# A change to a kernel

A Trainium2 kernel in Tile. Each change is traced through the code before it is run; then its result is given, and at the end why.

## The inputs

From the reference program:

~~~python
D_MODEL = 2048
BATCH = 1
SEQ = 512
DEPTH = 1
N_MIXERS = 4
PLE_DIM = 256
EPS = 1e-6
BLOCK = 128
SWA_HEADS = 32
SWA_KV_HEADS = 4
SWA_HEAD_DIM = 64
SWA_GROUP = SWA_HEADS // SWA_KV_HEADS
SWA_WIDTH = SWA_HEADS * SWA_HEAD_DIM
SWA_KV_WIDTH = SWA_KV_HEADS * SWA_HEAD_DIM
WINDOW = 128
REL_BUCKETS = 32
REL_MAX_DIST = 128
CONV_WIDTH = D_MODEL
CONV_TAPS = 3
SSM_WIDTH = D_MODEL
SSM_GROUP = 16
SSM_STATE = 64
SSM_GROUPS = SSM_WIDTH // SSM_GROUP
DT_MIN = 1e-3
DT_MAX = 1e-1
FOX_HEADS = 32
FOX_HEAD_DIM = 64
FOX_WIDTH = FOX_HEADS * FOX_HEAD_DIM
kernel_name = 'hybrid_swa_conv_s5_fox_trunk'
~~~

The reference program's inputs, by name, type and shape:

~~~text
x: float32 [1, 512, 2048]
p: float32 [1, 1, 512, 256]
norm_g: float32 [1, 2048]
final_g: float32 [2048]
rel_bias: float32 [32, 32]
swa_w_in: float32 [1, 2048, 4608]
swa_w_out: float32 [1, 2048, 2048]
swa_sinks: float32 [1, 32]
conv_w_in: float32 [0, 2048, 8192]
conv_kernel: float32 [0, 3, 2048]
conv_w_out: float32 [0, 2048, 2048]
ssm_w_in: float32 [0, 2048, 4096]
ssm_lam_re: float32 [0, 128, 64]
ssm_lam_im: float32 [0, 128, 64]
ssm_log_dt: float32 [0, 128]
ssm_b_re: float32 [0, 128, 64, 16]
ssm_b_im: float32 [0, 128, 64, 16]
ssm_c_re: float32 [0, 128, 16, 64]
ssm_c_im: float32 [0, 128, 16, 64]
ssm_d: float32 [0, 2048]
ssm_w_glu: float32 [0, 2048, 4096]
ssm_b_glu: float32 [0, 4096]
ssm_w_out: float32 [0, 2048, 2048]
fox_w_in: float32 [0, 2048, 8192]
fox_w_fg: float32 [0, 2048, 32]
fox_b_fg: float32 [0, 32]
fox_w_out: float32 [0, 2048, 2048]
ple_proj: float32 [1, 256, 2048]
ple_norm: float32 [1, 2048]
ple_gate: float32 [1, 2048, 2048]
~~~

## The kernel

This version passes the check below. Parts that the changes do not touch are left out, as marked.

~~~python
from contextlib import ExitStack
from functools import partial as partial_of
import numpy as np
import concourse.bass as bass
import concourse.tile as tile
from concourse import mybir
from concourse.masks import make_identity
from concourse._compat import with_exitstack
F32 = mybir.dt.float32
F32R = mybir.dt.float32r
AF = mybir.ActivationFunctionType
ALU = mybir.AluOpType
AX = mybir.AxisListType
PSUM = bass.MemoryType.PSUM
D = 2048
S = 512
P = 128
KC = D // P
NB = S // P
# ... lines 20 to 24 left out
HB = P // 2
QB = P // GROUP
# ... lines 27 to 31 left out
PLE = 256
# ... lines 33 to 46 left out
def trunk_kernel(ctx: ExitStack, tc: tile.TileContext, a: dict):
# ... lines 48 to 54 left out
    others = {"s": banks_s.enter_context(tc.tile_pool(name="psum_s", bufs=2, space=PSUM))}
# ... lines 56 to 59 left out
    acts = pool("acts", bufs=KC // 2)
    mid = ExitStack()
    more = mid.enter_context(tc.tile_pool(name="more", bufs=KC // 2))
    def quarter(name):
        return whole.tile([P, 4, S], F32, tag="quarter", name=name)
    def bank(name, tag):
        return others.get(tag, psum).tile([P, 512], F32, tag=tag, name=name)
    WE = 1024
    class Weights:
        def __init__(self):
            self.srcs, self.raw, self.made, self.open = [], [], [], []
        def add(self, src):
            self.srcs.append(src)
        def load(self, upto):
            for i in range(len(self.raw), upto):
                self.raw.append(wpool.tile([P, WE], F32, tag="wraw", name=f"wraw{i}"))
# ... lines 76 to 83 left out
        def low(self):
            lo, raw, hi = self.open.pop(0)
# ... lines 86 to 90 left out
    def mm3(ps, sh, sl, mh, ml, first, last, more=False):
        nc.tensor.matmul(ps, sh, mh, start=first, stop=False, skip_group_check=more)
        nc.tensor.matmul(ps, sh, ml, start=False, stop=False, skip_group_check=more)
        nc.tensor.matmul(ps, sl, mh, start=False, stop=last, skip_group_check=more)
# ... lines 95 to 108 left out
    for _ in range(WARM):
# ... lines 110 to 116 left out
    def run(gen):
        for _ in gen:
            pass
    def rsqrt_mean(out, ssq, n, nm):
        w = out.shape[-1]
        ms = const.tile([P, w], F32, name=f"ms_{nm}")
        rt = const.tile([P, w], F32, name=f"rt_{nm}")
        y = const.tile([P, w], F32, name=f"y_{nm}")
        t = const.tile([P, w], F32, name=f"t_{nm}")
        nc.vector.tensor_scalar(ms, ssq, 1.0 / n, EPS, op0=ALU.mult, op1=ALU.add)
        nc.scalar.activation(rt, ms, AF.Sqrt)
        yield
        nc.vector.reciprocal(y, rt)
        nc.vector.tensor_mul(t, y, y)
        nc.vector.tensor_mul(t, t, ms)
        nc.vector.tensor_scalar(t, t, -0.5, 1.5, op0=ALU.mult, op1=ALU.add)
        nc.vector.tensor_mul(out, y, t)
    kinds, upto = [], {"q": 2, "g": 0}
    for kind in "qq" + "qqqqggg" * (KVH - 1) + "ggggggg":
        kinds.append((kind, upto[kind]))
        upto[kind] += 1
    for kind, c in kinds:
        for n in range(2):
            W.add(a["w_gate_in" if kind == "g" else "w_q"][c][:, n * WE : (n + 1) * WE])
    for k in range(KC):
# ... lines 142 to 150 left out
        room = acts if k < KC // 2 else more
# ... lines 152 to 209 left out
    def make_q(n, e, lo):
# ... lines 211 to 215 left out
        src = raw_q[kv, b // 2][:, :, b % 2 * P : b % 2 * P + P].rearrange("p u (g q) -> p g u q", q=QB)
        at = q.rearrange("p g (u e) q -> p g u e q", e=2)
# ... lines 218 to 275 left out
    U, T, PT, O, gates, biases = {}, {}, {}, {}, {}, {}
# ... lines 277 to 289 left out
        src = diffs["all"][:, (n - 1) * S : n * S]
# ... lines 291 to 343 left out
    def biased(i):
# ... lines 345 to 348 left out
        seen, pr = views(i)
        if g < 2:
            out = pr[:, :, :n]
            for u in range(2):
                at = (2 - g) * HB - (s + u) * QB
                nc.vector.tensor_add(out[:, u], s_ps[:, u, :n], bias[:, at : at + n])
            nc.vector.tensor_add(out, s_ps[:, :, n : 2 * n], out)
        else:
            fold = HB if odd or s else 2 * QB
            w = t.shape[-1]
            at = 1 + s * QB
# ... lines 360 to 367 left out
    SM = {}
    def exps(i):
        seen, sm = views(i)[0], SM[i]
# ... lines 371 to 379 left out
    def turn(i):
        pr = views(i)[1]
        T.pop(i)
        pt = PT[i] = bank(f"pt{i}", "t")[:, :256]
        for u in range(2):
            nc.tensor.transpose(pt[:, u * P : (u + 1) * P], pr[:, u, :], ident)
# ... lines 386 to 389 left out
    def low(i):
# ... lines 391 to 394 left out
        if g >= 2:
# ... lines 396 to 399 left out
            sign = -1 if g % 2 else 1
            for low in range(2):
                nc.gpsimd.affine_select(
                    out=cols(own[places[g % 2 ^ low]]), in_=cols(r[here, low].bitcast(F32)),
                    pattern=[[sign * QB, 2], [0, GROUP], [sign, QB]], compare_op=ALU.is_ge, fill=0.0,
                    base=sign * s * QB - g % 2, channel_multiplier=-sign,
                )
        PT[i] = (r, own)
    def weigh(i):
        kv, j, g, s = where(i)
        n, b = divmod(g, 2)
        r, own = PT.pop(i)
        if j == 0:
            U[kv] = apool.tile([P, 4, S], F32, tag="u", name=f"u{kv}", bufs=2)
        if j % 2 == 0:
            O[kv] = bank(f"o{i}", "o").rearrange("p (g u e q) -> p g u e q", u=4, e=2, q=QB)
# ... lines 416 to 418 left out
        for low in range(2):
            nc.tensor.matmul(out, first, r[:, low], start=low == 0, stop=own is None and low == 1)
        if own is not None:
# ... lines 422 to 426 left out
    def cross(i):
        kv, j, g, s = where(i)
        if s:
            tmp = TMP[i] = apool.tile([P, 4, 4, QB], F32, tag="tmp", name=f"tmp{i}", bufs=1)
            for e, (o, x) in enumerate(sides):
                nc.scalar.copy(tmp[o], O[kv][x, :, :, e, :])
    def merge(i):
        kv, j, g, s = where(i)
        if s:
            tmp, ops = TMP.pop(i), O[kv]
            dst = U[kv][:, :, g * HB : (g + 1) * HB].rearrange("p u (g q) -> p g u q", q=QB)
            for e, (o, x) in enumerate(sides):
                nc.vector.tensor_add(dst[o], ops[o, :, :, e, :], tmp[o])
        if j == STEPS - 1:
            for c in range(4 * kv, 4 * kv + 4):
                weighed.add(c)
                if c in open_gates:
                    due.append(c)
    weighed, open_gates, due = set(), set(), []
    ah, al = {}, {}
    def gate_value():
        c = due.pop(0)
        src = gates[c // 4][:, c % 4, :]
# ... lines 450 to 452 left out
    def evac_gate(c, ps):
        if c % 4 == 0:
            gates[c // 4] = quarter(f"gate{c // 4}")
        g = gates[c // 4][:, c % 4, :]
        nc.vector.tensor_mul(g, ps, rb)
        nc.scalar.activation(ps, g, AF.Tanh, scale=0.5)
        def rest():
            nc.vector.scalar_tensor_tensor(out=g, in0=ps, scalar=1.0, in1=g, op0=ALU.add, op1=ALU.mult)
            open_gates.add(c)
            if c in weighed:
                due.append(c)
        fill.append((None, rest))
    fill = []
# ... lines 466 to 479 stand in the diff
        t = tc.dram_tile([P, WE], F32, name=nm)
        copies.append((t, first))
        adds.append((t, more))
        return t
    def small_sum(of, q, first, more):
        for i in range(2):
            small[of, q, i] = sum_of(first(i), more(i), f"small_{of}_{q}_{i}")
    def large_sum(nm, p, only=range(2)):
        for jj in only:
            for m in range(4):
                first = {7: (1, 2), 5: (1, 1)}.get(p)
                summed[nm, p, jj, m] = sum_of(
                    block(nm, *first, jj, m) if first else summed[nm, 7 if p == 6 else 6, jj, m],
# ... lines 493 to 498 stand in the diff
    small_sum(2, 6, lambda i: small[2, 7, i], lambda i: small_piece(0, 0, i))
    large_sum("w_out", 6)
    small_sum(2, 4, lambda i: small[2, 6, i], lambda i: small_piece(1, 0, i))
# ... lines 502 to 524 stand in the diff
            self.specs, self.base, self.made, self.grown, self.due = [], {}, {}, {}, []
            self.first4, self.last4 = 0, 0
        def add(self, kind, srcs, key=None):
            self.specs.append((kind, srcs, key))
        def _prepare(self, i):
            kind, src, key = self.specs[i]
            if kind == "grow":
                t = self.grown[key]
                nc.gpsimd.dma_start(t, src, accum_op=ALU.add)
            else:
                if kind == "seed":
                    t = self.grown[key] = rooms[0].tile([P, WE], F32, tag="grown", name=f"grown{i}", bufs=8)
                elif FIRST_RING <= i < LAST_RING:
# ... lines 538 to 540 left out
                nc.sync.dma_start(t.rearrange("p (k c) -> p k c", k=2) if kind == "proj" else t, src)
            self.base[i] = t
        def _split(self, i):
            raw = self.base.pop(i)
# ... lines 545 to 549 left out
            nc.scalar.copy(hi, raw)
            nc.vector.tensor_sub(lo, raw, hi.bitcast(F32))
            self.made[i] = tuple([t[:, :512], t[:, 512:]] for t in (hi, lo))
        def split_last(self, k, hi, lo):
            i = len(self.specs) - 8 + k
            raw = self.base.pop(i)
            nc.scalar.copy(hi, raw)
            nc.vector.tensor_sub(lo, raw, hi.bitcast(F32))
            self.made[i] = tuple([t[:, :512], t[:, 512:]] for t in (hi, lo))
        done = 0
        def ahead(self, i):
            last = len(self.specs) - 9
            for n in range(max(i, 0), min(i + REACH, last) + 1):
                kind = self.specs[n][0]
                if n in self.base or n < self.done or kind == "grow":
                    continue
                if FIRST_RING <= n < LAST_RING:
# ... lines 567 to 573 stand in the diff
                self.done += 1
        def get(self, i):
            self.ahead(i)
            kind, _, key = self.specs[i]
# ... lines 578 to 591 stand in the diff
            self.nm, self.made = nm, {}
        def forms(self):
            v = lambda r, c: gates[2 + c][:, :, 256 + r * P : 256 + (r + 1) * P]
            v11, v12, v21, v22 = v(0, 0), v(0, 1), v(1, 0), v(1, 1)
            for q in ORDER_IN:
                src, sub = {
                    1: (v11, None), 7: (v11, (v21, v11)), 6: (v11, (v22, v11)), 2: (v12, None),
                    5: (v21, (v21, v22)), 4: (v22, None), 3: (v12, (v12, v11)),
# ... lines 600 to 602 left out
                fh = acts.tile([P, 4, P], F32R, tag="ah", name=f"ih{q}")
                fl = acts.tile([P, 4, P], F32R, tag="al", name=f"il{q}")
                if q == 1:
                    nc.scalar.mul(fh, src, -1.0)
                    nc.vector.scalar_tensor_tensor(
                        out=fl, in0=src, scalar=-1.0, in1=fh.bitcast(F32), op0=ALU.mult, op1=ALU.subtract
                    )
                else:
                    nc.scalar.copy(fh, src)
# ... lines 612 to 621 stand in the diff
                5: (t5, (v21, v22)), 4: (v22, None), 3: (t, (v12, t)),
# ... lines 623 to 629 stand in the diff
                    out=fl, in0=src, scalar=-1.0, in1=fh.bitcast(F32), op0=ALU.mult, op1=ALU.subtract
                )
            else:
                nc.scalar.copy(fh, src)
                nc.vector.tensor_sub(fl, src, fh.bitcast(F32))
            ahead[q] = fh, fl
            yield
    inside = Inside("w_out")
    SHARED = [(3, 0, 0), (3, 0, 1), "n", (3, 0, 2), "n", "n", (3, 0, 3), "n", (3, 1, 0), "n", "n", (3, 1, 1), "n", "n", (3, 1, 2), (3, 1, 3)]
    SHARED += ["n"] * (14 - SHARED.count("n"))
    OUT = [(p, jj, m) for p in (1, 7) for jj in range(2) for m in range(4)]
    for n in (15, 14):
        OUT.insert(n, "m")
    for p, between in ((6, "01111011"), (5, "11101110")):
        for n in range(8):
            OUT.append((p, n // 4, n % 4))
# ... lines 646 to 652 stand in the diff
            smalls = [(q, i) for q in ORDER_IN for i in range(2)]
            for step in OUT:
                if step == "m":
                    q, i = smalls.pop(0)
                    raw = {1: (0, 0), 2: (1, 0), 3: (1, 1)}.get(q)
                    B.add("one", small_piece(*raw, i) if raw else small[2, q, i])
                    continue
                if step == "n":
                    q, i = parts.pop(0)
                    raw = {1: (0, 0), 2: (1, 0), 3: (1, 1)}.get(q)
                    B.add("one", large_piece(*raw, i) if raw else small[4, q, i])
                    continue
                p, jj, m = step
                if (nm, p) in SUMS:
                    src = summed[nm, p, jj, m]
                else:
                    src = block(nm, *{1: (1, 1), 2: (2, 1), 3: (2, 2), 6: (1, 1)}[p], jj, m)
# ... lines 670 to 698 stand in the diff
        def steps(self, p):
            self.made[p] = []
            for h in range(2):
                a11, a21 = self.q[h][:, :, :256], self.q[h][:, :, 256:]
                a12, a22 = self.q[2 + h][:, :, :256], self.q[2 + h][:, :, 256:]
                if self.nm == "o":
                    src, sub = {
                        1: (a11, None), 7: (a11, (a21, a11)), 2: (a12, None), 6: (a11, (a22, a11)),
                        5: (a21, (a21, a22)), 3: (a12, (a12, a11)), 4: (a22, None),
# ... lines 708 to 714 stand in the diff
                    nc.vector.tensor_sub(src, *sub)
                    yield
                for n in range(2):
                    v = src[:, 2 * n : 2 * n + 2]
                    fh = acts.tile([P, 2, 256], F32R, tag="ah", name=f"fh{self.nm}{p}_{h}{n}")
                    fl = acts.tile([P, 2, 256], F32R, tag="al", name=f"fl{self.nm}{p}_{h}{n}")
                    if p == 1:
                        nc.scalar.mul(fh, v, -1.0)
                        nc.vector.scalar_tensor_tensor(
                            out=fl, in0=v, scalar=-1.0, in1=fh.bitcast(F32), op0=ALU.mult, op1=ALU.subtract
                        )
                    else:
                        nc.scalar.copy(fh, v)
                        nc.vector.tensor_sub(fl, v, fh.bitcast(F32))
                    self.made[p].append((fh, fl))
                    yield
    out_forms = Forms(gates, "o")
    first_form = out_forms.steps(1)
    def projections():
        for m, (kind, c) in enumerate(kinds):
            ps = bank(f"{kind}ps{c}", "p")
            for k in range(KC):
                if m == len(kinds) - 1 and k % 8 == 0:
                    B.ahead(k // 8 - 2)
                if m == len(kinds) - 1 and k in (2, 5, 12, 14):
                    next(first_form, None)
                wh, wl = W.made[2 * m + k // 8]
                mm3(ps, wh[:, k % 8, :], wl[:, k % 8, :], xh[k], xl[k], k == 0, k == KC - 1)
                if k == KC - 1:
                    if kind == "q":
# ... lines 745 to 747 left out
                yield
    proj = projections()
# ... lines 750 to 757 left out
    at = 0
    def ksteps(n):
        nonlocal at
        for _ in range(n):
            while len(W.made) <= min(at // 8, len(W.srcs) - 1):
                W.split()
            at += 1
            next(proj)
    def splits(ahead):
        return len(W.made) <= min(at // 8 + ahead, len(W.srcs) - 1)
    for n in range(2 * 2):
        while splits(2):
            W.split()
        ksteps(8)
        for v in range(SUM_START // 4):
            sum_weights(n * (SUM_START // 4) + v)
# ... lines 774 to 782 left out
    for i in range(blocks + 3):
# ... lines 784 to 792 left out
        while W.open:
            W.low()
        if 2 <= i < blocks + 2:
            turn(i - 2)
# ... lines 797 to 825 left out
        todo = left // (blocks + 2 - i) if i < blocks + 2 else 0
        left -= todo
        ksteps(todo)
        if i < blocks:
            for n in range(i * SUM_REST // blocks, (i + 1) * SUM_REST // blocks):
                sum_weights(SUM_START + n)
    while W.open:
        W.low()
    for _ in proj:
        pass
    while fill:
        fill.pop(0)[1]()
    while due:
# ... lines 839 to 842 left out
    late = pool("late", reuse_waits="tile")
    rooms.append(late)
    spare = late.tile([P, 2 * WE], F32R, name="spare")
    rooms.append(spare)
    B.first4, B.last4 = FOURTH
    x1 = [late.tile([P, NB, 512], F32, name=f"x1_{j}") for j in range(4)]
    fg = late.tile([P, D], F32, name="fg")
    pTh = late.tile([P, 2, S], F32R, name="pTh")
    pTl = late.tile([P, 2, S], F32R, name="pTl")
    ssq2 = const.tile([P, NB, 4], F32, name="ssq2")
    ssq3 = const.tile([P, NB, 5], F32, name="ssq3")
    chain = {}
# ... lines 855 to 883 stand in the diff
        nc.gpsimd.dma_start(
            x1[j][:, 2:], a["x"].rearrange("(t p) d -> p t d", p=P)[:, 2:, j * 512 : (j + 1) * 512], accum_op=ALU.add
        )
    def partial(nm):
        return late.tile([P, 2, 2, 512], F32, tag="partial", name=nm, bufs=2)
    def squares(t, j):
        junk = late.tile([P, 512], F32, tag="junk", name=f"junk{j}_{t}", bufs=3)
        nc.scalar.activation(junk, x1[j][:, t, :], AF.Square, accum_out=ssq2[:, t, j : j + 1])
    hT = {}
    VECTOR_TURNS = {(6, 0), (7, 0)}
    def turn(kp, th, tag):
        g = kp // 2
        if g not in hT:
            hT[g] = quarter(f"hT{g}")
        tp = bank(f"tp{kp}_{th}", tag)
        for n in range(2):
            k = 2 * kp + n
            for tb in range(2):
                src = x1[k // 4][:, 2 * th + tb, (k % 4) * P : (k % 4 + 1) * P]
                nc.tensor.transpose(tp[:, (2 * n + tb) * P : (2 * n + tb + 1) * P], src, ident)
        for n in range(2):
            k = 2 * kp + n
            out, src = hT[g][:, k % 4, th * 256 : th * 256 + 256], tp[:, n * 256 : n * 256 + 256]
            if (kp, th) in VECTOR_TURNS:
                nc.vector.tensor_scalar_mul(out, src, pn[:, k : k + 1])
# ... lines 909 to 915 stand in the diff
            1: [(c11, -1)], 2: [(c11, 1)], 7: [(c22, 1), (c21, -1)], 6: [(c21, -1)], 5: [(c22, 1)], 3: [(c12, 1)],
            4: [(c21, 1)],
        }[p]
        for (j, t), sign in whither:
            xt = x1[j][:, t, :]
            if p == 7:
                nc.scalar.mul(xt, ps, float(sign))
            elif sign > 0:
# ... lines 924 to 928 left out
    def part(p, jj):
        ps = banks(p, jj, "o")
        f = out_forms.made[p]
        first = p not in (6, 5, 3)
        for m in range(4):
            fh, fl = f[m]
            bh, bl = B.get(at)
            for kk in range(2):
                k = 2 * m + kk
                for tb in range(2):
                    mm3(ps[tb], fh[:, kk, blk(tb)], fl[:, kk, blk(tb)], bh[kk], bl[kk], first and k == 0, k == 7, not first)
            if m == 3:
                posts = [partial_of(add_y, p, jj, tb, ps[tb]) for tb in range(2)]
                if p == 1:
                    held[p, jj] = posts
# ... lines 944 to 954 stand in the diff
            for i in range(2):
                bh, bl = B.get(at)
                fh, fl = forms[q]
                for kk in range(2):
# ... lines 959 to 972 stand in the diff
                nc.vector.tensor_add(xt, ps, xt)
            else:
                nc.vector.tensor_sub(xt, xt, ps)
            if q in (2, 5, 3, 4):
                squares(t, j)
    def turns_of(*v):
        for kp, th, tag in v:
            turn(kp, th, tag)
# ... lines 981 to 987 stand in the diff
        (5, 1, 1): [inner_forms], (5, 1, 2): [inner_forms], (5, 1, 3): [inner_forms], (3, 0, 0): [inner_forms],
        (3, 0, 1): [partial_of(turn, 0, 0, "o")],
        (3, 0, 3): [inner_forms, partial_of(turn, 1, 0, "o")], 4: [inner_forms], 6: [inner_forms],
        (3, 1, 0): [partial_of(turn, 2, 0, "o")],
        (3, 1, 1): [partial_of(turn, 3, 0, "o")],
        7: [partial_of(turn, 4, 0, "s")], 8: [partial_of(turn, 5, 0, "s"), ple_first],
        9: [partial_of(turn, 4, 1, "o"), ple_first], 10: [partial_of(turn, 6, 0, "p"), partial_of(turn, 7, 0, "p")],
        11: [partial_of(turn, 5, 1, "o"), ple_first],
        12: [partial_of(turn, 6, 1, "o"), ple_first], 13: [partial_of(turn, 7, 1, "o")],
    }
    extra[7, 0, 2] = extra[7, 1, 0] = [smalls]
    extra[6, 0, 0] = [partial_of(add_x, 0), partial_of(add_x, 1)]
    extra[6, 0, 1] = [partial_of(add_x, 2), partial_of(add_x, 3)]
    order = ExitStack()
    order.enter_context(
        tc.manual_schedule(
# ... lines 1004 to 1011 stand in the diff
            order.close()
        if step == "n":
            next(inner)
            step, p = seen, None
            seen += 1
        elif step == "m":
            next(inner2)
            step, p = ("m", seen2), None
            seen2 += 1
            if seen2 % 2 == 0:
                next(smalls, None)
        else:
            p, jj, m = step
            if m == 0:
                made[p, jj] = part(p, jj)
                later.extend(held.pop(waiting.get((p, jj)), ()))
            next(made[p, jj], None)
        for _ in range(len(later) if step in (8, 9) else -(-len(later) // 2)):
            later.pop(0)()
        later.extend(coming)
        coming.clear()
        if step in x_at:
            load_x(x_at[step])
        if p in ahead and (p != 5 or seen2 >= 10):
            next(ahead[p], None)
            if (jj, m) == (1, 3):
# ... lines 1038 to 1045 stand in the diff
    pT = wpool.tile([P, WE], F32, tag="wraw", name="pT").rearrange("p (k t) -> p k t", k=2)
    nc.sync.dma_start(pT, a["pT"])
    nc.scalar.copy(pTh, pT)
# ... lines 1049 to 1055 stand in the diff
    def gated(t, j, zin, z, e_ps, c=slice(0, 512)):
        n = done[t]
        done[t] += 1
        xt = x1[j][:, t, c]
        nc.scalar.activation(z, zin, AF.Sigmoid, scale=rstd2[:, t : t + 1])
        yield
        nc.vector.tensor_mul(z, e_ps[:, c], z)
        nc.vector.tensor_add(xt, xt, z)
        yield
# ... lines 1065 to 1070 left out
    def gain(j):
        return fg[:, j * 512 : (j + 1) * 512]
# ... lines 1073 to 1075 left out
        queue.dma_start(a["out"][t * P : (t + 1) * P, j * 512 : (j + 1) * 512], x1[j][:, t, :])
    def row(t, j, yn):
        xt = x1[j][:, t, :]
        nc.vector.scalar_tensor_tensor(out=xt, in0=xt, scalar=yn, in1=gain(j), op0=ALU.mult, op1=ALU.mult)
    def written():
        ctx.enter_context(
            tc.manual_schedule(
                engines={getattr(mybir.EngineType, v) for v in ("PE", "SP", "DVE", "Activation", "Pool")}
# ... lines 1084 to 1101 stand in the diff
                nc.vector.tensor_add(v7, ps[tb], v7)
                zs.append((2 + tb, 2 + jj, v7, v7))
            else:
                zs.append((tb, 2 + jj, ps[tb], late.tile([P, 512], F32, tag="junk", name=f"z{jj}_{tb}", bufs=3)))
        return [gated(*z, e[z[0]]) for z in zs]
    def gate_later(*v):
        zs = gate(*v)
        if zs:
# ... lines 1110 to 1116 stand in the diff
            return
        if k % 2:
# ... lines 1119 to 1155 stand in the diff
        for n, v in enumerate(less or ()):
            nc.tensor.matmul(ps[:, c], minus, v, start=n == 0, stop=False)
        for k in range(8):
            fh, fl = f[k // 2]
            bh, bl = B.made[at_ple[4, jj] + k // 2]
            mm3(ps[:, c], fh[:, k % 2, blk(tb)], fl[:, k % 2, blk(tb)], bh[k % 2][:, c], bl[k % 2][:, c], k == 0 and not less, k == 7)
        e_ps = embed(2 + tb, w[jj], e_tag, c)
        z = s2[:, jj, tb, c]
        def opened():
            if less:
                return gated(2 + tb, jj, ps[:, c], z, e_ps, c)
            nc.vector.tensor_sub(z, ps[:, c], z)
            return gated(2 + tb, jj, z, z, e_ps, c)
        return opened
    two = gate(3, 1, ps, e)
    for g in two:
        next(g)
    minus = late.tile([P, P], F32R, name="minus")
    less = [late.tile([P, 256], F32R, name=f"less{n}") for n in range(2)]
    nc.scalar.mul(minus, ident, -1.0)
    nc.scalar.copy(less[0], s2[:, 1, 1, 256:])
    nc.vector.tensor_sub(less[1], s2[:, 1, 1, 256:], less[0].bitcast(F32))
    for g in two:
        next(g)
    split_last(7)
    for g in two:
        run(g)
    yn2 = const.tile([P, 3], F32, name="yn2")
    ssum = const.tile([P, 3], F32, name="ssum")
    nc.vector.tensor_reduce(ssum[:, :2], ssq3[:, :2, :4], axis=AX.X, op=ALU.add)
    root = rsqrt_mean(yn2[:, :2], ssum[:, :2], D, "r3")
    next(root)
    g = block(0, 0, "s", "o")()
    run(root)
    next(g)
# ... lines 1191 to 1193 left out
    next(g)
    run(g)
# ... lines 1196 to 1198 left out
    g = block(1, 0, "s", "t")()
    next(g)
    for j in (2, 3):
        by_gain(2, j)
    next(g)
    run(g)
    for j in (2, 3):
        by_gain(3, j)
    nc.vector.tensor_reduce(ssum[:, 2:], ssq3[:, 2, :4], axis=AX.X, op=ALU.add)
    root = rsqrt_mean(yn2[:, 2:], ssum[:, 2:], D, "r4")
    next(root)
    g = block(0, 1, "p", "o")()
    run(root)
    next(g)
# ... lines 1213 to 1215 left out
    for j in (2, 3):
        nc.scalar.mul(x1[j][:, 2, :], x1[j][:, 2, :], yn2[:, 2:])
# ... lines 1218 to 1220 left out
    base, ms, rt, im, ys, nw, yn = (const.tile([P, 1], F32, name=f"{v}_3") for v in ("base", "ms", "rt", "im", "ys", "nw", "yn"))
# ... lines 1222 to 1299 left out
~~~

## The check

Each version is built for the chip and then run in the instruction-level simulator with its race detector on. The run must end, and the outputs must be finite and agree with the reference within bounds. A version can fail by a data race, a semaphore race, a deadlock, NaN or inf, wrong values, a read of memory that it has not written, or a refusal by the build. The simulator fills memory that was never written with NaN and refuses most reads of bytes that still belong to an earlier tile. Tile gives a tile its slot at its first write; tiles of one tag take their slots in the order in which the code first writes them, while other ready work may be reordered; a deadlock over slots is found when the kernel is built. The race detector takes semaphore waits and drains, with what follows from them, as order. Queue order serves between TensorE's matmuls and transposes, except in the row-tile case below; on another engine it does not order a compute instruction's write after an earlier compute instruction's read, whatever the distance. It also counts as data races, when nothing orders them, two engines on one PSUM bank and 32-partition quadrant, reads included; two matmuls from different row tiles of one tiling mode into one bank and quadrant; and two Pool instructions in which different Q7 cores both read or both write the same 16 partitions, the cores being counted from each operand's start partition. A wait on an engine's compute instruction covers its earlier compute instructions. Most reads of SBUF or PSUM bytes last written under another tensor's name are refused, padding included.

## Change 1, to the kernel above

~~~diff
--- before.py
+++ after.py
@@ -466,14 +466,16 @@
     def blk(t):
         return slice(t * P, (t + 1) * P)
     rooms = []
-    ORDER_OUT, ORDER_PLE = (1, 7, 2, 6, 5, 3, 4), (2, 7, 1, 6, 5, 3, 4)
+    ORDER_PLE = (1, 7, 6, 5, 3, 4)
     summed, copies, adds = {}, [], []
     def block(nm, r, c, jj, m):
         return a[nm][2 * (c - 1) + jj, 4 * (r - 1) + m]
     SUMS = [("w_out", 7), ("w_out", 5), ("w_out", 6), ("ple_gate", 7), ("ple_gate", 5)]
     small = {}
-    def small_piece(kh, jj, i):
-        return block("w_out", 2, 1, jj, 2 * kh + i)
+    def small_piece(kh, jj, i, nm="w_out"):
+        return block(nm, 2, 1, jj, 2 * kh + i)
+    def gate_piece(*v):
+        return small_piece(*v, "ple_gate")
     def large_piece(kh, jj, i):
         return summed["w_out", 4, jj, 2 * kh + i]
     def sum_of(first, more, nm):
@@ -493,6 +495,7 @@
                     block(nm, *{7: (2, 2), 5: (1, 2), 6: (1, 1), 4: (2, 1)}[p], jj, m),
                     f"{nm}_{p}_{jj}_{m}",
                 )
+    large_sum("ple_gate", 5, (0,))
     small_sum(2, 7, lambda i: small_piece(0, 1, i), lambda i: small_piece(1, 1, i))
     small_sum(2, 5, lambda i: small_piece(0, 0, i), lambda i: small_piece(0, 1, i))
     large_sum("w_out", 7)
@@ -502,23 +505,36 @@
     large_sum("w_out", 5)
     large_sum("w_out", 4)
     large_sum("ple_gate", 7, (0,))
+    small_sum("g", 7, lambda i: gate_piece(0, 1, i), lambda i: gate_piece(1, 1, i))
+    small_sum("g", 5, lambda i: gate_piece(0, 0, i), lambda i: gate_piece(0, 1, i))
     small_sum(4, 7, lambda i: large_piece(1, 1, i), lambda i: large_piece(0, 1, i))
     for i in range(2):
         small[4, 5, i] = large_piece(0, 1, i)
         copies.append(None)
         adds.append((small[4, 5, i], large_piece(0, 0, i)))
+    small_sum("g", 6, lambda i: small["g", 7, i], lambda i: gate_piece(0, 0, i))
     large_sum("ple_gate", 7, (1,))
     small_sum(4, 6, lambda i: small[4, 7, i], lambda i: large_piece(0, 0, i))
-    large_sum("ple_gate", 5, (0,))
+    small_sum("g", 4, lambda i: small["g", 6, i], lambda i: gate_piece(1, 0, i))
+    for n in range(2):
+        copies.append(None)
+        adds.append(None)
     small_sum(4, 4, lambda i: small[4, 6, i], lambda i: large_piece(1, 0, i))
+    LATE_SUMS = len(copies)
     large_sum("ple_gate", 5, (1,))
-    SUM_START = 8
+    late_sums = [(c, v) for c, v in zip(copies[LATE_SUMS:], adds[LATE_SUMS:])]
+    del copies[LATE_SUMS:], adds[LATE_SUMS:]
+    SUM_START = 16
     SUM_REST = 2 * len(copies) + 6 - SUM_START
+    def late_copy(n):
+        nc.sync.dma_start(*late_sums[n][0])
+    def late_add(n):
+        nc.gpsimd.dma_start(*late_sums[n][1], accum_op=ALU.add, max_dma_last_dim=8192)
     def sum_weights(i):
         if i % 2 == 0 and i // 2 < len(copies):
             if copies[i // 2]:
                 nc.sync.dma_start(*copies[i // 2])
-        elif i % 2 == 1 and 0 <= i // 2 - 3 < len(adds):
+        elif i % 2 == 1 and 0 <= i // 2 - 3 < len(adds) and adds[i // 2 - 3]:
             nc.gpsimd.dma_start(*adds[i // 2 - 3], accum_op=ALU.add, max_dma_last_dim=8192)
     class Pieces:
         def __init__(self):
@@ -567,7 +583,9 @@
                     sooner = len(rooms) > 0
                 else:
                     sooner = kind == "seed" and n <= i + 6
-                if sooner or n <= i + 3:
+                    if n >= LAST_RING and kind != "seed":
+                        sooner = n <= i + AHEAD and sum(self.specs[v][0] in ("one", "proj") for v in self.base) < 3
+                if sooner or (n <= i + 3 and n < LAST_RING):
                     self._prepare(n)
             while self.done <= min(i + (3 if self.first4 <= i < self.last4 - 2 else 2), last):
                 self._split(self.done)
@@ -578,14 +596,13 @@
             if kind in ("seed", "grow"):
                 n = next((n for n in range(i + 1, len(self.specs)) if self.specs[n][2] == key), None)
                 if n is not None:
-                    self.due.append((i + 6, partial_of(self._prepare, n)))
+                    self.due.append((i + (6 if self.specs[i][0] == "seed" else GROW), partial_of(self._prepare, n)))
             while self.due and self.due[0][0] <= i:
                 self.due.pop(0)[1]()
             return self.made.pop(i)
     B = Pieces()
-    FIRST_RING, LAST_RING, REACH = 4, 68, 9
+    FIRST_RING, LAST_RING, REACH, AHEAD, GROW = 4, 68, 9, 7, 12
     FOURTH = 6, 68
-    FINAL_G = 6
     ORDER_IN = (1, 7, 6, 2, 5, 4, 3)
     class Inside:
         def __init__(self, nm):
@@ -612,10 +629,10 @@
                     nc.vector.tensor_sub(fl, src, fh.bitcast(F32))
                 self.made[q] = fh, fl
                 yield
-    def small_forms(ahead):
-        v = lambda r, c: gates[2 + c][:, :, r * P : (r + 1) * P]
+    def small_forms(ahead, of, temps, room):
+        v = lambda r, c: of[2 + c][:, :, r * P : (r + 1) * P]
         v11, v12, v21, v22 = v(0, 0), v(0, 1), v(1, 0), v(1, 1)
-        t, t5 = (fg[:, n * 512 : (n + 1) * 512].rearrange("p (k t) -> p k t", k=4) for n in range(2))
+        t, t5 = (temps[:, n * 512 : (n + 1) * 512].rearrange("p (k t) -> p k t", k=4) for n in range(2))
         for n, q in enumerate(ORDER_IN):
             src, sub = {
                 1: (v11, None), 7: (t, (v21, v11)), 6: (t, (v22, t)), 2: (v12, None),
@@ -623,7 +640,7 @@
             }[q]
             if sub:
                 nc.vector.tensor_sub(src, *sub)
-            fh, fl = (w[:, n % 2].rearrange("p (k t) -> p k t", k=4) for w in (pTh, pTl))
+            fh, fl = room(n)
             if q == 1:
                 nc.scalar.mul(fh, src, -1.0)
                 nc.vector.scalar_tensor_tensor(
@@ -646,7 +663,17 @@
             if between[n] == "1":
                 OUT.append("m")
     OUT += SHARED
-    def add_stage(nm, order):
+    PLE = [(1, n // 4, n % 4) for n in range(8)]
+    for n in range(8):
+        PLE.append((7, n // 4, n % 4))
+        if n in (5, 6):
+            PLE.append("m")
+    for n in range(8):
+        PLE += [(6, n // 4, n % 4), "m"]
+    PLE += [(5, 0, 0), "m", (5, 0, 1), "m", (5, 0, 2), ("e", 1, 0), (5, 0, 3), "m", (5, 1, 0), "m"]
+    PLE += [(5, 1, 1), ("e", 1, 1), (5, 1, 2), ("e", 5, 0), (5, 1, 3), ("e", 5, 1)]
+    PLE += [(3, 0, m) for m in range(4)] + [("e", 3, 0)] + [(3, 1, m) for m in range(4)] + [("e", 3, 1)]
+    def add_stage(nm):
         at = {}
         if nm == inside.nm:
             parts = [(q, i) for q in ORDER_IN for i in range(2)]
@@ -670,29 +697,32 @@
                 B.add("one", src)
             return
         def add_embeds(p, jj):
-            if nm == "ple_gate" and p in (1, 5, 3, 4):
-                j = jj + 2 * (p in (5, 3))
-                B.add("proj", a["ple_proj"].rearrange("(k p) d -> p k d", p=P)[:, :, j * 512 : (j + 1) * 512])
-        for p in order:
-            for jj in range(2):
-                if nm == "ple_gate" and (p, jj) == (4, 0):
-                    for v in range(2):
-                        at["e", v] = len(B.specs)
-                        add_embeds(p, v)
+            j = jj + 2 * (p in (5, 3))
+            B.add("proj", a["ple_proj"].rearrange("(k p) d -> p k d", p=P)[:, :, j * 512 : (j + 1) * 512])
+        smalls = [(q, i) for q in ORDER_IN for i in range(2)]
+        for step in PLE + [("e", 4, 0), ("e", 4, 1)] + [(4, n // 4, n % 4) for n in range(8)]:
+            if step == "m":
+                q, i = smalls.pop(0)
+                raw = {1: (0, 0), 2: (1, 0), 3: (1, 1)}.get(q)
+                B.add("one", gate_piece(*raw, i) if raw else small["g", q, i])
+                continue
+            if step[0] == "e":
+                at[step] = len(B.specs)
+                add_embeds(*step[1:])
+                continue
+            p, jj, m = step
+            if m == 0:
                 at[p, jj] = len(B.specs)
-                for m in range(4):
-                    if (nm, p) in SUMS:
-                        src = summed[nm, p, jj, m]
-                    else:
-                        src = block(nm, *{1: (1, 1), 2: (2, 1), 3: (2, 2), 6: (1, 1), 4: (2, 1)}[p], jj, m)
-                    growing = 7, 6, 4
-                    kind = "seed" if p == growing[0] else "grow" if p in growing else "one"
-                    B.add(kind, src, (nm, jj, m) if p in growing else None)
-                if p != 4:
-                    add_embeds(p, jj)
+            if (nm, p) in SUMS:
+                src = summed[nm, p, jj, m]
+            else:
+                src = block(nm, *{1: (1, 1), 3: (2, 2), 6: (1, 1), 4: (2, 1)}[p], jj, m)
+            growing = 7, 6, 4
+            kind = "seed" if p == growing[0] else "grow" if p in growing else "one"
+            B.add(kind, src, (nm, jj, m) if p in growing else None)
         return at
-    add_stage(inside.nm, ORDER_OUT)
-    at_ple = add_stage("ple_gate", ORDER_PLE)
+    add_stage(inside.nm)
+    at_ple = add_stage("ple_gate")
     class Forms:
         def __init__(self, quarters, nm):
             self.q, self.nm, self.made = quarters, nm, {}
@@ -708,7 +738,7 @@
                     }[p]
                 else:
                     src, sub = {
-                        2: (a12, None), 7: (a21, (a21, a11)), 1: (a11, None), 6: (a21, (a22, a21)),
+                        7: (a21, (a21, a11)), 1: (a11, None), 6: (a21, (a22, a21)),
                         5: (a11, (a11, a21)), 3: (a12, (a12, a21)), 4: (a22, None),
                     }[p]
                 if sub:
@@ -855,29 +885,23 @@
     def banks(p, jj, nm):
         if p in (6, 5, 3):
             return chain[jj]
-        tag = ("to" if p == 7 or (nm, p) == ("o", 2) else "sp")[jj]
+        tag = ("to" if p == 7 else "sp")[jj]
         ps = [bank(f"{nm}{p}_{jj}_{tb}", tag) for tb in range(2)]
         if p == 1:
             chain[jj] = ps
         return ps
     later = []
-    def some_later(parts):
-        for _ in range(-(-len(later) // parts)):
-            later.pop(0)()
-    def unit(p, jj, at, forms, todo):
-        ps = banks(p, jj, forms.nm)
-        f = forms.made[p]
+    def unit(p, jj, ps):
+        f = ple_forms.made[p]
         first = p not in (6, 5, 3)
         for m in range(4):
-            bh, bl = B.get(at[p, jj] + m)
+            bh, bl = B.get(at)
             for kk in range(2):
                 k = 2 * m + kk
                 fh, fl = f[m]
                 for tb in range(2):
                     mm3(ps[tb], fh[:, kk, blk(tb)], fl[:, kk, blk(tb)], bh[kk], bl[kk], first and k == 0, k == 7, not first)
-            some_later(4 - m)
-            todo()
-        return ps
+            yield
     def load_x(j):
         nc.sync.dma_start(x1[j][:, :2], a["x"].rearrange("(t p) d -> p t d", p=P)[:, :2, j * 512 : (j + 1) * 512])
     def add_x(j):
@@ -909,7 +933,7 @@
             else:
                 nc.scalar.mul(out, src, pn[:, k : k + 1])
     ple_forms = Forms(hT, "g")
-    ple_first = ple_forms.steps(2)
+    ple_first = ple_forms.steps(1)
     def add_y(p, jj, tb, ps):
         c11, c12, c21, c22 = ((2 * v + jj, 2 * u + tb) for u in range(2) for v in range(2))
         whither = {
@@ -944,11 +968,11 @@
                 else:
                     coming.extend(posts)
             yield
-    def inner_part(p, forms, tags):
+    def inner_part(p, forms, tags, put):
         x = None
         for q in ORDER_IN:
             if q in (1, 7, 2, 4):
-                ps = bank(f"o{p}_{q}", tags[q])
+                ps = bank(f"i{p}_{q}", tags[q])
                 x = ps if q == 1 else x
             else:
                 ps = x
@@ -959,14 +983,14 @@
                     k = 2 * i + kk
                     mm3(ps, fh[:, k], fl[:, k], bh[kk], bl[kk], q in (1, 7, 2, 4) and k == 0, k == 3, q in (6, 5, 3))
                 if i == 1:
-                    coming.append(partial_of(add_in, p, q, ps))
+                    coming.append(partial_of(put, p, q, ps))
                 yield
+    WHITHER = {
+        1: [((0, 0), -1)], 2: [((0, 0), 1)], 7: [((1, 1), 1), ((1, 0), -1)], 6: [((1, 0), -1)],
+        5: [((1, 1), 1)], 3: [((0, 1), 1)], 4: [((1, 0), 1)],
+    }
     def add_in(p, q, ps):
-        whither = {
-            1: [((0, 0), -1)], 2: [((0, 0), 1)], 7: [((1, 1), 1), ((1, 0), -1)], 6: [((1, 0), -1)],
-            5: [((1, 1), 1)], 3: [((0, 1), 1)], 4: [((1, 0), 1)],
-        }[q]
-        for (r, c), sign in whither:
+        for (r, c), sign in WHITHER[q]:
             j, t = c, (2 if p == 4 else 0) + r
             xt = x1[j][:, t, :]
             if sign > 0:
@@ -981,7 +1005,9 @@
     x_at = {(1, 1, 2): 0, (7, 0, 2): 1, (6, 1, 1): 2, (6, 1, 3): 3}
     waiting = {(7, 0): (1, 0), (6, 0): (1, 1)}
     small_made = {}
-    smalls = small_forms(small_made)
+    smalls = small_forms(
+        small_made, gates, fg, lambda n: (w[:, n % 2].rearrange("p (k t) -> p k t", k=4) for w in (pTh, pTl))
+    )
     held, coming = {}, []
     inner_forms = inside.forms()
     extra = {
@@ -1004,8 +1030,8 @@
             engines={getattr(mybir.EngineType, v) for v in ("PE", "SP", "Pool", "DVE", "Activation")}
         )
     )
-    made, inner, seen = {}, inner_part(4, inside.made, {1: "t", 4: "t", 7: "o", 2: "o"}), 0
-    inner2, seen2 = inner_part(2, small_made, {1: "t", 7: "t", 2: "o", 4: "o"}), 0
+    made, inner, seen = {}, inner_part(4, inside.made, {1: "t", 4: "t", 7: "o", 2: "o"}, add_in), 0
+    inner2, seen2 = inner_part(2, small_made, {1: "t", 7: "t", 2: "o", 4: "o"}, add_in), 0
     ahead = {p: out_forms.steps(n) for p, n in zip((1, 7, 6, 5), (7, 6, 5, 3))}
     for at, step in enumerate(OUT):
         if at == 20:
@@ -1038,8 +1064,6 @@
                 run(ahead[p])
         for f in extra.get(step, ()):
             next(f, None) if hasattr(f, "send") else f()
-        if step == FINAL_G:
-            nc.sync.dma_start(fg, a["final_g"].partition_broadcast(P))
     run(ple_first)
     rstd2 = const.tile([P, NB], F32, name="rstd2")
     ss2 = const.tile([P, NB], F32, name="ss2")
@@ -1049,7 +1073,7 @@
     nc.vector.tensor_sub(pTl, pT, pTh.bitcast(F32))
     done = {t: 0 for t in range(NB)}
     def embed(t, w, tag, c=slice(0, 512)):
-        e_ps = bank(f"e{t}_{done[t]}", tag)
+        e_ps = bank(f"e{t}_{at}_{c.start}", tag)
         for k in range(2):
             mm3(e_ps[:, c], pTh[:, k, blk(t)], pTl[:, k, blk(t)], w[0][k][:, c], w[1][k][:, c], k == 0, k == 1)
         return e_ps
@@ -1084,18 +1108,26 @@
             )
         )
     s2, s7 = partial("s2"), partial("s7")
+    c11 = fg.rearrange("p (j t c) -> p j t c", j=2, t=2)
+    temps = late.tile([P, 2 * 512], F32, name="temps")
+    def put_in(p, q, ps):
+        for (r, c), sign in WHITHER[q]:
+            v = c11[:, c, r]
+            if sign > 0:
+                nc.vector.tensor_add(v, ps, v)
+            else:
+                nc.vector.tensor_sub(v, v, ps)
     turns = [(kp, 1) for kp in range(4)]
     def gate(p, jj, ps, e):
         zs = []
         for tb in range(2):
             v2, v7 = s2[:, jj, tb], s7[:, jj, tb]
-            if p == 2:
-                nc.scalar.copy(v2, ps[tb])
-            elif p == 7:
+            if p == 7:
                 nc.scalar.copy(v7, ps[tb])
+            elif p == 1 and not e:
+                nc.scalar.mul(c11[:, jj, tb], ps[tb], -1.0)
             elif p == 1:
-                nc.vector.tensor_sub(v2, v2, ps[tb])
-                zs.append((tb, jj, v2, v2))
+                zs.append((tb, jj, c11[:, jj, tb], c11[:, jj, tb]))
             elif p == 6:
                 nc.vector.tensor_add(v2, ps[tb], v7)
             elif p == 5:
@@ -1110,7 +1142,7 @@
             z, y = zs
             later[:0] = [lambda: (next(z), next(y)), lambda: next(z), lambda: next(y), lambda: (run(z), run(y))]
     rooms4 = {}
-    early = {(6, 1, 2): 0, (5, 0, 2): 1, (5, 0, 3): 2, (5, 1, 2): 3, (5, 1, 3): 4, (3, 0, 3): 5, (3, 1, 2): 6}
+    early = {(5, 1, 1): 0, (5, 1, 2): 1, (5, 1, 3): 2, (3, 0, 0): 3, (3, 0, 2): 4, (3, 1, 0): 5, (3, 1, 2): 6}
     def split_last(k):
         if k == 0:
             B.split_last(k, spare[:, :WE], spare[:, WE:])
@@ -1119,37 +1151,66 @@
             rooms4[(k - 1) // 2] = quarter(f"last{k}").rearrange("p k t -> p (k t)").bitcast(F32R)
         lo = late.tile([P, WE], F32R, tag="grown", name=f"low{k}", bufs=8)
         B.split_last(k, rooms4[(k - 1) // 2][:, (k - 1) % 2 * WE : ((k - 1) % 2 + 1) * WE], lo)
-    for n, p in enumerate(ORDER_PLE[:-1]):
-        nxt = ple_forms.steps(ORDER_PLE[n + 1])
-        if n == 1:
+    FINAL_G = 3, 1, 0
+    gate_made = {}
+    gate_smalls = small_forms(
+        gate_made, hT, temps,
+        lambda n: (acts.tile([P, 4, P], F32R, tag=f"a{v}", name=f"g{v}{n}") for v in "hl"),
+    )
+    inner = inner_part("g", gate_made, {1: "t", 7: "t", 2: "o", 4: "o"}, put_in)
+    E_TAGS = {(1, 0): "o", (1, 1): "t", (5, 0): "o", (5, 1): "t", (3, 0): "o", (3, 1): "t"}
+    psums, made, seen = {}, {}, 0
+    for at, step in enumerate(PLE, len(OUT)):
+        if step == (7, 0, 0):
             written()
-        for jj in range(2):
-            calls = iter(range(4))
-            def todo():
-                k = early.get((p, jj, next(calls)))
-                if turns:
-                    turn(*turns.pop(0), "t")
-                    if not turns:
-                        nc.vector.tensor_reduce(ss2, ssq2, axis=AX.X, op=ALU.add)
-                        run(rsqrt_mean(rstd2, ss2, D, "r2"))
-                    return
+        if step == "m":
+            next(inner)
+            seen += 1
+            if seen % 2 == 0:
+                next(gate_smalls, None)
+        elif step[0] == "e":
+            while later:
+                later.pop(0)()
+            p, jj = step[1:]
+            w = B.get(at)
+            e = {t: embed(t, w, E_TAGS[p, jj]) for t in ((2, 3) if p == 5 else (0, 1))}
+            if (p, jj) != (3, 1):
+                later.insert(0, partial_of(gate_later, p, jj, psums[p, jj], e))
+        else:
+            p, jj, m = step
+            if m == 0:
+                psums[p, jj] = banks(p, jj, "g")
+                made[p, jj] = unit(p, jj, psums[p, jj])
+                if jj == 0:
+                    nxt = ple_forms.steps(ORDER_PLE[ORDER_PLE.index(p) + 1])
+            next(made[p, jj])
+            for _ in range(-(-len(later) // 2)):
+                later.pop(0)()
+            if turns:
+                turn(*turns.pop(0), "t")
+                if not turns:
+                    nc.vector.tensor_reduce(ss2, ssq2, axis=AX.X, op=ALU.add)
+                    run(rsqrt_mean(rstd2, ss2, D, "r2"))
+            else:
                 next(nxt, None)
-                if p == 2:
+                if p == 1:
                     next(nxt, None)
-                if k is not None:
-                    split_last(k)
-            ps = unit(p, jj, at_ple, ple_forms, todo)
-            e = {}
-            if p in (1, 5, 3):
-                w = B.get(at_ple[p, jj] + 4)
-                for t in (0, 1) if p in (1, 3) else (2, 3):
-                    e[t] = embed(t, w, "to"[jj])
-            if (p, jj) != (3, 1):
-                later.insert(0, partial_of(gate_later, p, jj, ps, e))
-        run(nxt)
+                if step in early:
+                    split_last(early[step])
+            if m == 3 and p in (1, 7, 6):
+                later.insert(0, partial_of(gate_later, p, jj, psums[p, jj], {}))
+            if (jj, m) == (1, 3):
+                run(nxt)
+            if step in ((7, 0, 2), (7, 1, 0)):
+                next(gate_smalls)
+            if step == FINAL_G:
+                nc.sync.dma_start(fg, a["final_g"].partition_broadcast(P))
+        later.extend(coming)
+        coming.clear()
     while later:
         later.pop(0)()
-    w = [B.get(at_ple["e", jj]) for jj in range(2)]
+    ps = psums[3, 1]
+    w = [B.get(at_ple["e", 4, jj]) for jj in range(2)]
     f = ple_forms.made[4]
     def block(jj, tb, tag, e_tag, c=slice(0, 512), less=None):
         ps = bank(f"last{jj}_{tb}_{c.start}", tag)
~~~

### Trace

1. The diff, in order:
 - `ORDER_PLE` drops 2. `gate_piece` reads B21 of `ple_gate`.
 - The weight-sum list is reordered. It gains `small["g", 7/5/6/4]` and two `None` pairs. `LATE_SUMS` cuts off its tail into `late_sums`, with helpers `late_copy` and `late_add`. `SUM_START` goes from 8 to 16.
 - `Pieces.ahead` gets a limit of three unsplit pieces past `LAST_RING`, and grow pieces come due at `GROW` = 12.
 - `small_forms` takes its source, its temporaries and its room as arguments.
 - A `PLE` step list replaces the nested loops. `add_stage` builds specs from it.
 - `Forms` drops 2. `banks` and `unit` change, `ple_first` makes form 1, and `inner_part` takes `put`.
 - `final_g` is loaded at step (3, 1, 0). `embed` is renamed by `at`.
 - `c11` is a view of `fg`. `temps` is a new 4 KiB tile per partition. `put_in` and the `PLE` loop on PSUM tags s, p, t, o are new, and `gate` is changed.

2. Are the sums chained in a legal order? `copies[n]` goes out at call 2n and `adds[n]` at call 2n+7, so a copy that reads sum m needs n at least m+4. The indices are: `ple_gate` 5 half 0 at 0-3, small 2/7 at 4-5, small 2/5 at 6-7, `w_out` 7 at 8-15, small 2/6 at 16-17, `w_out` 6 at 18-25, small 2/4 at 26-27, `w_out` 5 at 28-35, `w_out` 4 at 36-43, `ple_gate` 7 half 0 at 44-47, g7 at 48-49, g5 at 50-51, small 4/7 at 52-53, small 4/5 at 54-55, g6 at 56-57, `ple_gate` 7 half 1 at 58-61, small 4/6 at 62-63, g4 at 64-65, `None` at 66-67, small 4/4 at 68-69. The tightest chain is small 4/6 to 4/4, a distance of 6; g7 to g6 and g6 to g4 are 8. The `None` pairs are skipped by `if copies[i // 2]` and `and adds[i // 2 - 3]`. Order holds for all 70 entries.

3. What happens to entries 70-73? `large_sum("ple_gate", 5, (1,))` makes four DRAM tiles through `t = tc.dram_tile([P, WE], F32, name=nm)` and only appends their DMA arguments. Then `late_sums = [...]` takes those four, and `del copies[LATE_SUMS:], adds[LATE_SUMS:]` removes them from both lists. `sum_weights` is bounded by `len(copies)` and `len(adds)`, now 70, so it never issues them. The remaining issuers are `nc.sync.dma_start(*late_sums[n][0])` in `late_copy` and the Pool DMA in `late_add`.

4. Is either helper called? Both names are new, so a call can only stand on an added line. The added lines are all in the diff. `late_copy` and `late_add` occur there only as `def`. The `extra` table is unchanged between its hunks, and the new loop calls `turn`, `split_last`, `next(gate_smalls)` and the `final_g` load, nothing else from the sums. The four tiles therefore have no writer.

5. Are they read? `SUMS` holds `("ple_gate", 5)`, so in `add_stage` the steps (5, 1, 0) to (5, 1, 3) take `src = summed[nm, p, jj, m]` with kind "one". `OUT` has 68 entries: 18 for products 1 and 7, 14 for 6, 14 for 5, 22 in `SHARED`. From 68, p 1 is 68-75, p 7 runs to 85, p 6 to 101, and (5, 1, 0..3) are specs 110, 112, 114, 116. `_prepare(110)` runs `nc.sync.dma_start(..., src)` when `ahead` reaches it, by i = 108 at the latest, since `_split` pops `base[i + 2]`. That DMA reads a DRAM tile nobody wrote. It is unconditional.

6. Spec indices elsewhere: specs total 138, `e` 4 stands at 128-129 and the last eight at 130-137, so `len(self.specs) - 8 + k` agrees. Seed 76 comes due at 82, prepares 86, and 86 is split at `ahead(84)`; seed 85 comes due at 91 for 100. Grow 86 comes due at 98 for 130, grow 100 at 112 for 137. The first `split_last` is at 112. These close.

7. Can `ahead` leave `base[i + 2]` missing under the limit of three? Pieces are prepared in index order and the limit counts only unsplit "one" and "proj" pieces. At i = 65 `done` is 68, so 68, 69 and 70 go in before 68 is split. At i = 67, 69 is split, leaving 70 and 71 beside `pT`. The wanted index is always the lowest. It closes, save that the `wraw` buffer count is left out.

8. Does the `c11` view collide? Fourteen "m" steps run two per q in (1, 7, 6, 2, 5, 4, 3). After (5, 0, 1) twelve are done, so column 0 has q 1, 7, 6, 2 and 4; `("e", 1, 0)` empties `later` before `embed`. q 3 ends at 111 and `("e", 1, 1)` is 113. `("e", 5, 0)` drains the gates of column 1, long before `FINAL_G` at 123 overwrites `fg`. The first write, `nc.scalar.mul(c11[:, jj, tb], ps[tb], -1.0)`, is popped by (7, 0, 0). Sound.

9. Does form 3 overwrite a12 before the small forms read it? The seven small forms come at (7, 0, 2), (7, 1, 0) and after "m" 2, 4, 6, 8, 10; the tenth is 101, and `steps(3)` starts at 102. Closed.

10. Slots: `acts` has eight per tag. At (7, 1, 1) there live four forms of 6, two small ones and two of 7, eight in all; at (6, 1, 1) two of 6, four of 5 and two small, again eight. No ninth is needed. PSUM: q 1 takes "t" at 82, after the copies of (7, 0) popped at 80; `e` 1/0 takes "o" after q 2 and q 4 are put; `e` 1/1 takes "t" after q 3. Chain reads come before the next product: (6, 1) is popped at 102 against 110, (5, 1) at 118 against 123.

11. Remaining doubts: the SBUF total with `temps` cannot be formed, as pools are left out. The local name `PLE` hides the constant 256; any use of it in the function is not printed. Neither supports a build refusal on the printed lines.

12. The fault of steps 3 to 5 is certain on every schedule: specs 110, 112, 114 and 116 load four DRAM tiles whose copy and add are never issued. The simulator should meet an unwritten read at the first of these DMAs, before any NaN can travel on to an output. The forecast is a read of memory never written.

Verdict before the run: it reads memory that it has not written, or goes out of bounds (chance of passing: 3 in 100).

### Result

The version produced NaN or inf.

~~~text
NonfiniteError: ple_gate_5_1_0_812 has 131072 nan elements, 100%
~~~

## Trying a fix

Steps 3 to 5 found this fault: `ple_gate_5_1_0_812` is the first late tile, and its 131072 NaN elements are all of P × WE. The repair must call `late_copy` and `late_add` for all four entries before spec 110 is loaded; product 7's eight steps precede that.

~~~diff
--- before.py
+++ after.py
@@ -1198,4 +1198,6 @@
                 if step in early:
                     split_last(early[step])
+            if p == 7:
+                (late_add if jj else late_copy)(m)
             if m == 3 and p in (1, 7, 6):
                 later.insert(0, partial_of(gate_later, p, jj, psums[p, jj], {}))
~~~

Copies 0 to 3 go out at steps (7, 0, m), adds 0 to 3 at (7, 1, m), the last at spec 85. Spec 110 can be prepared from i = 103 at the earliest, so each load follows its copy and add and waits for them. No SBUF or PSUM is added. What remains is risk of a second fault behind the NaN: wrong values in the new inner product, or a race with the reused `fg`. The trace's counts make either less likely. Chance of passing: 80 in 100.

The patched version passed the check.

The passing run confirms a cure; the patched version was not run on a chip. All four sums are now formed, and no part of the change is given up. "must call ... for all four entries before spec 110 is loaded" is too strict: entry n is needed only before spec 110, 112, 114 or 116 in turn.

## Why change 1 failed

A list of DMA arguments issues nothing; a tile is written only by a call that uses them. Before the change these four pairs stood in `copies` and `adds`, and `sum_weights` issued them with the rest. The check's rule that never-written memory is NaN shows the loss at the tile itself.

A chip would be harmed too: the code never computes these weights, so the second half of product 5 would multiply whatever DRAM held.

The trace in hindsight. The forecast was right in cause and tile, but it named a read of unwritten memory as the result; the check reports the unwritten bytes as NaN in the tile itself. Step 4 decided it, with steps 3 and 5.

Step 7 is false in "At i = 65 `done` is 68, so 68, 69 and 70 go in": the limit of three lets 68 in at i = 63 and 69 at 64, and only 70 at 65. Its ending, 70 and 71 left at i = 67, recounts correctly. Its "Pieces are prepared in index order" holds only among the "one" and "proj" pieces: seeds escape the limit, so at i = 70 seed 76 goes in while 75 is held back, and grow pieces come through `due`.

The patched version keeps `temps`, the name `PLE` and the slot order, so its pass settles, for the check, step 11's doubts on space and the hidden constant, which rested on left-out lines, and the conclusions of steps 7 to 10.

To carry over. When a change moves work out of an issued list into a list of its own, look for the line that issues the new list, and check that each tile made there is written before its first read.
